# A change to a kernel

A Trainium2 kernel in Tile. Each change is traced through the code before it is run; then its result is given, and at the end why.

## The reference

~~~python
import math
import jax, jax.numpy as jnp
from jax import lax
import numpy as np
D_MODEL = 2048
BATCH = 1
SEQ = 512
DEPTH = 1
N_META = 16
BLOCK_Q = 128
SB_HEADS = 8
SB_HEAD_DIM = 128
SB_WIDTH = SB_HEADS * SB_HEAD_DIM
DIFF_HEADS = 8
DIFF_QK_DIM = 64
DIFF_V_DIM = 2 * DIFF_QK_DIM
DIFF_QK_WIDTH = DIFF_HEADS * 2 * DIFF_QK_DIM
DIFF_WIDTH = DIFF_HEADS * DIFF_V_DIM
MIX_WIDTH = SB_WIDTH + DIFF_WIDTH
IN_SIZES = (SB_WIDTH, SB_WIDTH, SB_WIDTH, SB_WIDTH,
            DIFF_QK_WIDTH, DIFF_QK_WIDTH, DIFF_WIDTH, DIFF_WIDTH)
IN_WIDTH = 4 * SB_WIDTH + 2 * DIFF_QK_WIDTH + 2 * DIFF_WIDTH
ROPE_THETA = 500000.0
ROT_DIM = DIFF_QK_DIM // 4
RMS_EPS = 1e-6
SUBLN_EPS = 1e-5
kernel_name = "hybrid_stickbreak_diffattn_layer"
def rms_norm(x, w, eps=RMS_EPS):
    xf = x.astype(jnp.float32)
    y = xf * lax.rsqrt(jnp.mean(xf * xf, axis=-1, keepdims=True) + eps)
    return (y * w.astype(jnp.float32)).astype(x.dtype)
def lambda_init_for(layer):
    return 0.8 - 0.6 * math.exp(-0.3 * layer)
def partial_rope(x, cos, sin):
    half = ROT_DIM // 2
    c = cos[None, :, None, None, :]
    s = sin[None, :, None, None, :]
    x1 = x[..., :half]
    x2 = x[..., half:ROT_DIM]
    return jnp.concatenate([x1 * c - x2 * s, x2 * c + x1 * s, x[..., ROT_DIM:]], axis=-1)
def stick_breaking_block(q, k, v, q_pos, k_pos):
    z = jnp.einsum('bhqd,bhkd->bhqk', q, k) / math.sqrt(q.shape[-1])
    mask = k_pos[None, :] < q_pos[:, None]
    log_beta = jax.nn.log_sigmoid(z)
    log_keep = jnp.where(mask, jax.nn.log_sigmoid(-z), 0.0)
    tail = lax.cumsum(log_keep, axis=3, reverse=True) - log_keep
    a = jnp.where(mask, jnp.exp(log_beta + tail), 0.0)
    return jnp.einsum('bhqk,bhkd->bhqd', a, v)
def diff_attention_block(q, k, v, lam, q_pos, k_pos):
    s = jnp.einsum('bhcqd,bhckd->bhcqk', q, k) / math.sqrt(q.shape[-1])
    mask = k_pos[None, :] <= q_pos[:, None]
    p = jax.nn.softmax(jnp.where(mask, s, -jnp.inf), axis=-1)
    w = p[:, :, 0] - lam * p[:, :, 1]
    return jnp.einsum('bhqk,bhkd->bhqd', w, v)
def setup_inputs(seed: int = 0) -> dict:
    key = jax.random.key(seed)
    ks = jax.random.split(key, 13)
    f32 = jnp.float32
    x = jax.random.normal(ks[0], (BATCH, SEQ, D_MODEL), f32)
    meta = jax.random.normal(ks[1], (N_META, D_MODEL), f32)
    norm_w = 1.0 + 0.02 * jax.random.normal(ks[2], (DEPTH, D_MODEL), f32)
    w_in = jax.random.normal(ks[3], (DEPTH, D_MODEL, IN_WIDTH), f32) * D_MODEL ** -0.5
    q_norm_w = 1.0 + 0.02 * jax.random.normal(ks[4], (DEPTH, DIFF_QK_DIM), f32)
    k_norm_w = 1.0 + 0.02 * jax.random.normal(ks[5], (DEPTH, DIFF_QK_DIM), f32)
    lambda_q1 = 0.1 * jax.random.normal(ks[6], (DEPTH, DIFF_QK_DIM), f32)
    lambda_k1 = 0.1 * jax.random.normal(ks[7], (DEPTH, DIFF_QK_DIM), f32)
    lambda_q2 = 0.1 * jax.random.normal(ks[8], (DEPTH, DIFF_QK_DIM), f32)
    lambda_k2 = 0.1 * jax.random.normal(ks[9], (DEPTH, DIFF_QK_DIM), f32)
    subln_w = 1.0 + 0.02 * jax.random.normal(ks[10], (DEPTH, DIFF_V_DIM), f32)
    w_out = jax.random.normal(ks[11], (DEPTH, MIX_WIDTH, D_MODEL), f32) * MIX_WIDTH ** -0.5
    return {"x": x, "meta": meta, "norm_w": norm_w, "w_in": w_in,
            "q_norm_w": q_norm_w, "k_norm_w": k_norm_w,
            "lambda_q1": lambda_q1, "lambda_k1": lambda_k1,
            "lambda_q2": lambda_q2, "lambda_k2": lambda_k2,
            "subln_w": subln_w, "w_out": w_out}
def reference(x, meta, norm_w, w_in, q_norm_w, k_norm_w, lambda_q1, lambda_k1,
              lambda_q2, lambda_k2, subln_w, w_out):
    f32 = jnp.float32
    b, seq = x.shape[0], x.shape[1]
    h = jnp.concatenate(
        [jnp.broadcast_to(meta[None].astype(x.dtype), (b, N_META, D_MODEL)), x], axis=1)
    t_all = h.shape[1]
    pos = jnp.arange(t_all, dtype=f32)
    inv_freq = ROPE_THETA ** (-jnp.arange(0, ROT_DIM, 2, dtype=f32) / ROT_DIM)
    ang = pos[:, None] * inv_freq[None, :]
    cos, sin = jnp.cos(ang), jnp.sin(ang)
    split_at = list(np.cumsum(IN_SIZES)[:-1])
    real_blocks = [(N_META + i * BLOCK_Q, N_META + (i + 1) * BLOCK_Q)
                   for i in range(seq // BLOCK_Q)]
    for l in range(DEPTH):
        last = l == DEPTH - 1
        q_start = N_META if last else 0
        blocks = ([] if last else [(0, N_META)]) + real_blocks
        lam_init = lambda_init_for(l)
        u = rms_norm(h, norm_w[l])
        proj = jnp.einsum('btd,de->bte', u, w_in[l])
        sb_q, sb_k, sb_v, sb_g, df_q, df_k, df_v, df_g = jnp.split(proj, split_at, axis=-1)
        def heads(t, n, d):
            return t.reshape(b, t.shape[1], n, d).transpose(0, 2, 1, 3).astype(f32)
        sbq = heads(sb_q[:, q_start:], SB_HEADS, SB_HEAD_DIM)
        sbk = heads(sb_k, SB_HEADS, SB_HEAD_DIM)
        sbv = heads(sb_v, SB_HEADS, SB_HEAD_DIM)
        dq = df_q.reshape(b, t_all, DIFF_HEADS, 2, DIFF_QK_DIM).astype(f32)
        dk = df_k.reshape(b, t_all, DIFF_HEADS, 2, DIFF_QK_DIM).astype(f32)
        dq = partial_rope(rms_norm(dq, q_norm_w[l]), cos, sin).transpose(0, 2, 3, 1, 4)
        dk = partial_rope(rms_norm(dk, k_norm_w[l]), cos, sin).transpose(0, 2, 3, 1, 4)
        dq = dq[:, :, :, q_start:]
        dv = heads(df_v, DIFF_HEADS, DIFF_V_DIM)
        lam = (jnp.exp(jnp.sum(lambda_q1[l].astype(f32) * lambda_k1[l].astype(f32)))
               - jnp.exp(jnp.sum(lambda_q2[l].astype(f32) * lambda_k2[l].astype(f32)))
               + lam_init)
        sb_outs, df_outs = [], []
        for (a, e) in blocks:
            q_pos = jnp.arange(a, e)
            k_pos = jnp.arange(e)
            qa, qe = a - q_start, e - q_start
            sb_outs.append(stick_breaking_block(
                sbq[:, :, qa:qe], sbk[:, :, :e], sbv[:, :, :e], q_pos, k_pos))
            df_outs.append(diff_attention_block(
                dq[:, :, :, qa:qe], dk[:, :, :, :e], dv[:, :, :e], lam, q_pos, k_pos))
        t_q = t_all - q_start
        sb_o = jnp.concatenate(sb_outs, axis=2).transpose(0, 2, 1, 3).reshape(b, t_q, SB_WIDTH)
        df_o = jnp.concatenate(df_outs, axis=2).transpose(0, 2, 1, 3)
        df_o = (rms_norm(df_o, subln_w[l], SUBLN_EPS) * (1.0 - lam_init)).reshape(b, t_q, DIFF_WIDTH)
        mixed = jnp.concatenate(
            [sb_o * jax.nn.silu(sb_g[:, q_start:].astype(f32)),
             df_o * jax.nn.silu(df_g[:, q_start:].astype(f32))], axis=-1).astype(h.dtype)
        y = jnp.einsum('bte,ed->btd', mixed, w_out[l])
        h = jnp.concatenate([h[:, :q_start], h[:, q_start:] + y], axis=1)
    return h[:, N_META:]
_drawn_inputs = setup_inputs
def setup_inputs(seed=0):
    import zlib
    import numpy as np
    out = dict(_drawn_inputs(seed))
    spreads = {}
    factors = {'norm_w': 3.761,
     'q_norm_w': 8.0,
     'k_norm_w': 8.0,
     'lambda_q1': 6.971,
     'lambda_k2': 8.0,
     'subln_w': 22.897}
    for name, (base, spread) in spreads.items():
        noise = np.random.default_rng([zlib.crc32(name.encode()), seed]).standard_normal(out[name].shape)
        drawn = base * np.exp(spread * noise) if base else spread * noise
        out[name] = __import__('jax').numpy.asarray(drawn.astype(out[name].dtype))
    for name, factor in factors.items():
        out[name] = (out[name] * factor).astype(out[name].dtype)
    return out
~~~

## The kernel

This version passes the check below. Parts that the changes do not touch are left out, as marked.

~~~python
import math
from contextlib import ExitStack
import numpy as np
import concourse.bacc as bacc
import concourse.bass as bass
import concourse.tile as tile
from concourse import mybir
from concourse.bass_utils import run_bass_kernel_spmd
F32 = mybir.dt.float32
F32R = mybir.dt.float32r
BF16 = mybir.dt.bfloat16
AF = mybir.ActivationFunctionType
ALU = mybir.AluOpType
AX = mybir.AxisListType
P = 128
META = 16
SEQ = 512
T = META + SEQ
QH = SEQ // 2
MH = META // 2
TH = QH + MH
KT = 16
NH = 8
NB = SEQ // P
# ... lines 25 to 31 stand in the diff
SUB_EPS = 1e-5
NEG = -1.0e30
SB_SCALE = 1.0 / math.sqrt(128.0)
DF_SCALE = 1.0 / 8.0
LAM_INIT = 0.8 - 0.6 * math.exp(-0.3 * 0)
C_ID, C_MSB, C_MDF, C_BLK, C_ONE = 0, 128, 256, 384, 512
C_COS = 640
C_SIN = C_COS + T
C_COL = C_SIN + T
C_N = C_COL + 8
M_NW, M_QW, M_KW, M_SW, M_LAM = 0, 16, 17, 18, 19
# ... lines 43 to 50 stand in the diff
        o += [("d_kv", h, 40 + h, 48 + h), ("d_qg", h, 32 + h, 56 + h)]
        o += [("s_kv", h, 8 + h, 16 + h), ("s_qg", h, h, 24 + h)]
    return o
def out_pairs():
    return [("o", 2 * i, 2 * i, 2 * i + 1) for i in range(8)]
def mix_order():
    return [e for h in range(NH) for e in (8 + h, h)]
def build(nc, tc, ctx, hT, win, wpl, xT, prm, cst, out):
    V, S, G, PE = nc.vector, nc.scalar, nc.gpsimd, nc.tensor
    hp = tc.high_priority
    cp = ctx.enter_context(tc.tile_pool(name="cp", bufs=1))
    up = ctx.enter_context(tc.tile_pool(name="up", bufs=1))
    wp = ctx.enter_context(tc.tile_pool(name="wp", bufs=1))
    ap_ = ctx.enter_context(tc.tile_pool(name="ap", bufs=1))
    ww = ctx.enter_context(tc.tile_pool(name="ww", bufs=1))
    sp = ctx.enter_context(tc.tile_pool(name="sp", bufs=1))
    pp = ctx.enter_context(tc.tile_pool(name="pp", bufs=2, space=bass.MemoryType.PSUM))
    dp = ctx.enter_context(tc.tile_pool(name="dp", bufs=1, space=bass.MemoryType.DRAM))
    def ps_at(name):
        return pp.tile([P, 1024], F32, tag="at", name=name)
    def ps_pj(name):
        return pp.tile([P, 512], F32, tag="pj", name=name, bufs=4)
    def st_tile(name):
        return ww.tile([P, T], F32, tag="st", name=name, bufs=5)
    def w1_tile(name, dt=F32):
        return ww.tile([P, T], dt, tag="w1", name=name, bufs=2)
    def w3_tile(name, dt=F32):
        return ww.tile([P, T], dt, tag="w3", name=name, bufs=1)
    def sh_tile(name):
        return ww.tile([P, T], F32, tag="sh", name=name)
    half = lambda t: t.rearrange("p (c n) -> p c n", c=2)
    def place(t, c, q):
        return [(t[:, META + c * QH:META + (c + 1) * QH], slice(0, QH))] + (
            [] if q else [(t[:, c * MH:(c + 1) * MH], slice(QH, TH))])
    half_ps = lambda t: t.rearrange("p (c n) -> p c n", c=2)[:, :, :TH]
    def split(hi, lo, src):
        S.activation(hi, src, AF.Copy)
        V.tensor_tensor(lo, src, hi.bitcast(F32), op=ALU.subtract)
    nc.scalar.preload_act_table_set("natural_log_exp_and_others")
    pr = cp.tile([P, M_LAM], F32, name="pr")
    nc.scalar.dma_start(pr, prm[:, :M_LAM])
    plan = pairs() + out_pairs()
# ... lines 93 to 99 stand in the diff
            nc.sync.dma_start(t, wpl[s])
        else:
            t = wp.tile([P, H, P], F32, tag="wr", name=f"wr{s}{which}", bufs=4)
            nc.sync.dma_start(t, win[s, QUADS.index(which)])
        raw[s, which] = t
    def w_loads(s):
        for which in (*QUADS, "pl") if s < len(plan) else ():
            w_load(s, which)
    def w_split(src, nm):
        n = src.shape[1]
        hi = wp.tile([P, 4, P], F32R, tag="wh", name=nm + "_h", bufs=5)[:, :n]
# ... lines 111 to 118 stand in the diff
            E = {"s1": G, "s2": G, "s4": V, "s3": V}[which] if s == 0 else G
            with hp(offset=600):
                E.tensor_tensor(raw[s, o][:, u], raw[s, x][:, u], raw[s, y][:, u], op=op)
    def w_prep(s, which, u=None, summed=False):
        for v in UNITS if u is None else (UNITS[u],):
            if which == "pl":
                v = slice(0, 2 * NP)
            elif not summed:
                w_sum(s, which, v)
            src = raw[s, SUMS[which][0] if which in SUMS else which]
            with hp(offset=600):
                wops.setdefault((s, which), []).append((v, *w_split(src[:, v], f"w{s}{which}{v.start}")))
            if which == "pl":
# ... lines 132 to 140 stand in the diff
    us = {k: tuple(up.tile([P, T], F32R, name=f"u{x}{k}") for x in "hl") for k in range(F, KT)}
    ut = [tuple(up.tile([P, 7, TH], F32R, name=f"ut{x}{k}") for x in "hl") for k in range(H)]
    def operands(k, x, y, n, E):
        hl = [t[:, :, :n] for t in ut[k]]
        xs, ys = half(x), half(y)
        split(*(t[:, B11] for t in hl), xs[:, 0])
        split(*(t[:, B21:B22 + 1] for t in hl), ys)
        for o, p, q in ((xs[:, 0], xs[:, 1], xs[:, 0]), (xs[:, 1], ys[:, 1], xs[:, 1]),
                        (ys[:, 1], ys[:, 1], xs[:, 0]), (ys[:, 0], ys[:, 0], ys[:, 1])):
            E.tensor_tensor(o, p, q, op=ALU.subtract)
        split(*(t[:, T1:T3 + 1] for t in hl), xs)
        split(*(t[:, T4:T2 + 1] for t in hl), ys)
    nw = lambda k: pr[:, M_NW + k:M_NW + k + 1]
    ones_in = ap_.tile([P, P], F32, tag="ath0", name="ones_in")
    V.memset(ones_in, 1.0 / 2048.0)
    cos_t = cp.tile([P, T], F32, name="cos_t")
    sin_t = cp.tile([P, T], F32, name="sin_t")
    rstd = cp.tile([P, T], F32, name="rstd")
    ps = ps_at("ps_ms")
    msv = half_ps(ps)
    hts = []
    for pool, tag, n in ((ww, "st", 5), (ww, "w1", 2), (ww, "w3", 1), (ww, "sh", 1), (sp, "vh", 1), (sp, "vl", 1)):
        hts += [pool.tile([P, T], F32, tag=tag, name=f"h_{tag}{j}", bufs=n) for j in range(n)]
    for pool, tag in ((sp, "sdk"), (ap_, "a")):
        t = pool.tile([P, 3, T], F32, tag=tag, name="h_" + tag)
        hts += [t[:, j] for j in range(3)]
    order_h = [k + j for k in range(H) for j in (0, H)] + list(range(F, KT))
    ht = dict(zip(order_h, hts))
    def h_load(k):
        nc.sync.dma_start(ht[k], hT[k])
    for j, k in enumerate(order_h):
        h_load(k)
        if j in (3, 5, 6, 7, 15):
            w_load(0, (*QUADS, "pl")[(3, 5, 6, 7, 15).index(j)])
    for j, k in enumerate(order_h):
        t = (cos_t, sin_t, rstd)[j % 3]
        if j in ():
            G.tensor_tensor(t, ht[k], ht[k], op=ALU.mult)
        else:
            S.activation(t, ht[k], AF.Square)
        for c in range(2):
            PE.matmul(msv[:, c], ones_in, t[:, c * TH:(c + 1) * TH], start=(j == 0), stop=(j == KT - 1))
        if k >= F:
            hi, lo = us[k]
            S.activation(hi, ht[k], AF.Copy, scale=nw(k))
            V.scalar_tensor_tensor(lo, ht[k], nw(k), hi.bitcast(F32), op0=ALU.mult, op1=ALU.subtract)
            continue
        V.tensor_scalar(ht[k], ht[k], nw(k), None, op0=ALU.mult)
# ... lines 189 to 198 stand in the diff
    nc.sync.dma_start(cols, cst[:, C_COL:C_COL + 8])
    nc.sync.dma_start(cos_t, cst[:, C_COS:C_COS + T])
    nc.sync.dma_start(sin_t, cst[:, C_SIN:C_SIN + T])
    blk64, e0, one128 = cols[:, 0:2], cols[:, 2:3], cols[:, 4:6]
    stage = st_tile("stage")[:, :512]
    nc.sync.dma_start(stage, cst[:, P:640])
    idb = cp.tile([P, P], BF16, name="idb")
    V.tensor_copy(idb, ident)
    msb = cp.tile([P, P], BF16, name="msb")
    V.tensor_copy(msb, stage[:, C_MSB - P:C_MSB])
    mdf = cp.tile([P, P], BF16, name="mdf")
    V.tensor_copy(mdf, stage[:, C_MDF - P:C_MDF])
    ones = cp.tile([P, 8], F32, name="ones")
    one = [ones[:, j:j + 1] for j in range(4)].pop
    ones_t = one()
    V.memset(ones_t, 1.0)
    mhalf = cp.tile([P, 2 * NKB], F32, name="mhalf")
    V.memset(mhalf, -0.5)
    t = w1_tile("rin_t")
    ms = w3_tile("rin_ms")
    for c in range(2):
        for dst, sl in place(ms, c, False):
            V.tensor_scalar(dst, msv[:, c, sl], EPS, None, op0=ALU.add)
    S.activation(t, ms, AF.Ln)
    S.activation(rstd, t, AF.Exp, scale=-0.5)
    G.tensor_tensor(t, rstd, rstd, op=ALU.mult)
    V.tensor_tensor(t, ms, t, op=ALU.mult)
    V.tensor_scalar(t, t, -0.5, 1.5, op0=ALU.mult, op1=ALU.add)
# ... lines 227 to 234 left out
    ps = ps_at("ps_rq")
# ... lines 236 to 245 left out
    V.tensor_tensor(rq2, rq, rq, op=ALU.mult)
    V.tensor_tensor(rk2, rk, rk, op=ALU.mult)
    nlam = one()
    lt = st_tile("lt")
    nc.sync.dma_start(lt[:, 128:384], prm[:, M_LAM:])
    lv = lt[:, 128:384].rearrange("p (a b d) -> p a b d", a=2, b=2)
    lt = lt[:, :128].rearrange("p (a d) -> p a d", a=2)
    ld = ones[:, 4:6]
    le = ones[:, 6:8]
    V.tensor_tensor(lt, lv[:, :, 0, :], lv[:, :, 1, :], op=ALU.mult)
    V.tensor_reduce(ld, lt, axis=AX.X, op=ALU.add)
    S.activation(le, ld, AF.Exp)
    V.tensor_tensor(nlam, le[:, 1:2], le[:, 0:1], op=ALU.subtract)
    V.tensor_scalar(nlam, nlam, -LAM_INIT, None, op0=ALU.add)
    qw8 = one()
    V.tensor_scalar(qw8, pr[:, M_QW:M_QW + 1], DF_SCALE, None, op0=ALU.mult)
    kw = pr[:, M_KW:M_KW + 1]
    sw8 = one()
    V.tensor_scalar(sw8, pr[:, M_SW:M_SW + 1], 1.0 - LAM_INIT, None, op0=ALU.mult)
    ops = {"s": us, "t": ut}
    def mm(o, w, u, start, stop, more=False):
        PE.matmul(o, w[0], u[0], start=start, stop=False, skip_group_check=more)
        PE.matmul(o, w[0], u[1], start=False, stop=False, skip_group_check=more)
        PE.matmul(o, w[1], u[0], start=False, stop=stop, skip_group_check=more)
    def product(o, ws, b, start=True, stop=True, more=False, u=None):
        m = o.shape[1]
        for v, *w in ws if u is None else (ws[u],):
# ... lines 273 to 348 stand in the diff
    G.memset(a_all, 0.0)
    a_t = [a_all[:, at_off[i]:at_off[i] + P * (i + 2)] for i in range(NB)]
    def v_tiles(raw_v, nm):
        G.tensor_tensor(raw_v, raw_v, rstd, op=ALU.mult)
        pt = ps_at(nm + "_pt")
        for b in range(NKB):
            m = min(P, T - b * P)
            PE.transpose(pt[:m, b * P:(b + 1) * P], raw_v[:, b * P:b * P + m], ident)
        vh = sp.tile([P, NKB, P], F32R, tag="vh", name=nm + "_vh")
        vl = sp.tile([P, NKB, P], F32R, tag="vl", name=nm + "_vl")
        pv = pt[:, :NKB * P].rearrange("p (b n) -> p b n", b=NKB)
        split(vh[:, :4], vl[:, :4], pv[:, :4])
        split(vh[:META, 4], vl[:META, 4], pv[:META, 4])
        return vh, vl
    def gate(g, nm, w_tile):
        gf = g[:, META:]
        G.tensor_tensor(gf, gf, rstd[:, META:], op=ALU.mult)
        sg = w_tile(nm + "_sg")[:, :SEQ]
        S.activation(sg, gf, AF.Sigmoid)
        G.tensor_tensor(gf, gf, sg, op=ALU.mult)
        return gf
    def s_views(ps, i):
        n = META + P * (i + 1)
        if n <= 512:
            return n, ps[:, :n], [(ps[:, :max(n, 256)], slice(0, max(n, 256)))], ps[:, n - P:n]
        v = half_ps(ps)
# ... lines 375 to 381 stand in the diff
            at = [ps_at(f"{nm}_at{j}") for j in range(2)]
        def turned(b):
            i0 = max(b - 1, 0)
            if last:
                pt = (at[0][:, :SEQ], at[1][:, :SEQ], at[1][:, SEQ:])[b % 3]
            else:
                pt = ps_at(f"{nm}_at{b}")[:, :SEQ]
            kk = P if b < 4 else META
            for i in range(i0, NB):
                PE.transpose(pt[:kk, i * P:(i + 1) * P], a_t[i][:, b * P:b * P + kk], ident)
            q0 = starts[b]
            h, l = (ap_.tile([P, SEQ - starts[b % 2]], F32R, tag=f"at{x}{b % 2}",
                             name=f"{nm}_a{x}{b}")[:kk, :SEQ - q0] for x in "hl")
            d = max(i0 * P, q0)
            split(h[:, d - q0:], l[:, d - q0:], pt[:kk, d:])
            if d > q0:
                for t in (h, l):
                    G.memset(t[:, :d - q0].bitcast(F32), 0.0)
            ops.append((b, kk, h, l))
# ... lines 401 to 407 stand in the diff
            qs = slice(starts[b], SEQ)
            for n_, (x, y) in enumerate(((vh, h), (vh, l), (vl, h))):
                PE.matmul(po[:, qs], x[:kk, b], y[:kk], start=(b == 0 and n_ == 0),
# ... lines 411 to 418 stand in the diff
    def mixed(e, gs):
        if e in order[-2:]:
            hi, lo = us[order.index(e)]
            split(half(hi)[:, :, :QH], half(lo)[:, :, :QH], half(gs))
        else:
            nc.sync.dma_start(mixed_d[e], gs)
    def sb_keys(hd, rk_, kst):
        nm = f"sb{hd}"
        yield 0.5
        G.tensor_tensor(rk_, rk_, rstd, op=ALU.mult)
        sk = sp.tile([P, 2, T], F32R, tag="sdk", name=nm + "_sk")
        split(sk[:, 0], sk[:, 1], rk_)
        kst.append(sk)
    def sb_head(hd, kst, rv, rq_, rg):
        nm = f"sb{hd}"
        sk = kst[0]
        kh, kl = sk[:, 0], sk[:, 1]
        qh, ql = (sp.tile([P, SEQ], F32R, tag=f"dq{j}", name=f"{nm}_q{j}") for j in range(2))
        split(qh, ql, rq_[:, META:])
        yield 2
        for i in range(NB):
            n, view, spans, diag = s_views(ps_at(f"{nm}_s{i}"), i)
            qs = slice(i * P, (i + 1) * P)
            for j, (o, cs) in enumerate(spans):
                PE.matmul(o, qh[:, qs], kh[:, cs], start=True, stop=False)
                if j == len(spans) - 1:
                    PE.matmul(diag, idb, msb, start=False, stop=False)
                PE.matmul(o, qh[:, qs], kl[:, cs], start=False, stop=False)
                PE.matmul(o, ql[:, qs], kh[:, cs], start=False, stop=True)
            keep = w1_tile(f"{nm}_k{i}")[:, :n]
            beta = w3_tile(f"{nm}_b{i}")[:, :n]
            S.activation(sview(keep, i), view, AF.Sigmoid, scale=nrqs[:, i:i + 1])
            S.activation(sview(beta, i), view, AF.Sigmoid, scale=rqs[:, i:i + 1])
            run = sh_tile(f"{nm}_r{i}")[:, :n]
            V.tensor_tensor_scan(run[:, ::-1], keep[:, ::-1], ones_t.to_broadcast([P, n]), 1.0,
                                 op0=ALU.mult, op1=ALU.mult)
            V.tensor_tensor(a_t[i][:, :n - 1], beta[:, :n - 1], run[:, 1:], op=ALU.mult)
            V.memset(a_t[i][:, n - 1:n], 0.0)
# ... lines 457 to 467 stand in the diff
        mixed(hd, gs)
        yield 1
    lo_half, hi_half = slice(0, 64), slice(64, 128)
    halves = (lo_half, hi_half)
    def rope(x, ts, nm):
        n = ts.stop - ts.start
        sh = sh_tile(nm + "_sh")[:, :n]
        V.stream_shuffle(sh, x, SHUF)
        G.tensor_tensor(sh, sh, sin_t[:, ts], op=ALU.mult)
        G.tensor_tensor(x, x, cos_t[:, ts], op=ALU.mult)
        V.tensor_tensor(x, x, sh, op=ALU.add)
    def small(nb, nm):
        return sp.tile([P, nb, 2], F32, tag="sm", name=nm, bufs=4)
    def rows_rsqrt(ms, nb, scale, scale2, eps, nm):
        bc = [P, nb, 2]
        m, r = small(nb, nm + "_m"), small(nb, nm + "_r")
        if scale2 is None:
            V.tensor_scalar(m, ms, eps, None, op0=ALU.add)
        else:
            V.tensor_tensor(m, ms, scale2.unsqueeze(2).to_broadcast(bc), op=ALU.mult)
            V.tensor_scalar(m, m, eps, None, op0=ALU.add)
        G.tensor_tensor(r, m, mhalf[:, :2 * nb].rearrange("p (a c) -> p a c", c=2), op=ALU.pow)
        if scale is not None:
            V.tensor_tensor(r, r, scale.unsqueeze(2).to_broadcast(bc), op=ALU.mult)
        return r
    def diff_q(hd, q, qst):
        nm = f"df{hd}"
        qf = q[:, META:]
        qsq = w1_tile(nm + "_qsq")[:, :SEQ]
        S.activation(qsq, qf, AF.Square)
        S.activation(qf, qf, AF.Copy, scale=qw8)
        yield 1.5
        pm = ps_at(nm + "_qm")
# ... lines 501 to 503 left out
        rope(qf, slice(META, T), nm + "_q")
        for c in range(2):
            t = sp.tile([P, SEQ], F32R, tag=f"dq{c}", name=f"{nm}_qs{c}")
            h = halves[c]
            S.activation(t[h], qf[h], AF.Copy)
            V.tensor_tensor(t[halves[1 - c]], qf[h], t[h].bitcast(F32), op=ALU.subtract)
            qst.append(t)
        qst.append(r)
        yield 4
    def diff_k(hd, k, kst):
        nm = f"df{hd}"
        ksq = w1_tile(nm + "_ksq")
        S.activation(ksq, k, AF.Square)
        S.activation(k, k, AF.Copy, scale=kw)
        yield 1.5
        pm = ps_at(nm + "_km")
# ... lines 520 to 523 left out
        G.memset(mk, 1.0)
# ... lines 525 to 531 left out
        bc = w3_tile(nm + "_bc")
        for c in range(2):
            nc.sync.dma_start(bc[halves[c]], rd[c:c + 1, :].to_broadcast([64, T]))
        rope(k, slice(0, T), nm + "_k")
# ... lines 536 to 538 left out
        for c in range(2):
            th, h = dk[:, c], halves[c]
            S.activation(th[h], k[h], AF.Copy)
            V.tensor_tensor(tl[h], k[h], th[h].bitcast(F32), op=ALU.subtract)
            V.tensor_copy(th[halves[1 - c]], th[h].bitcast(F32))
        kst.append(dk)
        yield 1
    def diff_head(hd, kst, rv, rq_, rg):
        nm = f"df{hd}"
        qst = []
        yield from diff_q(hd, rq_, qst)
        rqn = qst.pop()
        dk = kst[0]
        for i in range(NB):
            qs = slice(i * P, (i + 1) * P)
            pts = []
            sums = sp.tile([P, 2], F32, tag="sums", name=f"{nm}_sum{i}", bufs=2)
            for c in range(2):
                n, view, spans, diag = s_views(ps_at(f"{nm}_s{i}{c}"), i)
                for j, (o, cs) in enumerate(spans):
                    PE.matmul(o, qst[c][:, qs], dk[:, c, cs], start=True, stop=False)
                    if j == len(spans) - 1:
                        PE.matmul(diag, idb, mdf, start=False, stop=False)
                    PE.matmul(o, qst[c][halves[c], qs], dk[halves[c], 2, cs], start=False, stop=True)
                mxn = sp.tile([P, 1], F32, tag="mxn", name=f"{nm}_mx{i}{c}", bufs=4)
                V.tensor_reduce(mxn, view, axis=AX.XY if i == 3 else AX.X, op=ALU.max, negate=True)
                V.tensor_tensor(mxn, mxn, rqn[:, i, c:c + 1], op=ALU.mult)
                pt = (w1_tile, w3_tile)[c](f"{nm}_p{i}{c}")[:, :n]
                S.activation(sview(pt, i), view, AF.Exp, bias=mxn, scale=rqn[:, i, c:c + 1],
                             accum_out=sums[:, c:c + 1])
                pts.append(pt)
            rec = sp.tile([P, 2], F32, tag="rec", name=f"{nm}_rec{i}", bufs=2)
            V.reciprocal(rec, sums)
            cf = sp.tile([P, 1], F32, tag="cf", name=f"{nm}_cf{i}", bufs=2)
# ... lines 573 to 585 stand in the diff
        yield 2
        pm = ps_at(nm + "_om")
        for i in range(NB):
            PE.matmul(pm[:, 2 * i:2 * i + 2], osq[:, i * P:(i + 1) * P], one128, start=True, stop=True)
        r = rows_rsqrt(pm[:, 0:8].rearrange("p (a c) -> p a c", c=2), NB, None, None, SUB_EPS, nm + "_o")
        rd = dp.tile([1, SEQ], F32, tag="ro", name=nm + "_ro", bufs=2)
        nc.sync.dma_start(rd.rearrange("o (b p) -> p (o b)", p=P), r[:, :, 0])
        bc = w3_tile(nm + "_bo")[:, :SEQ]
        nc.sync.dma_start(bc, rd.to_broadcast([P, SEQ]))
        V.scalar_tensor_tensor(gs, gs, sw8, bc, op0=ALU.mult, op1=ALU.mult)
        while hd == NH - 1 and not projected:
            yield 1
        mixed(8 + hd, gs)
        yield 1
    class Pace:
        def __init__(self):
            self.gen, self.left = None, 0.0
        def start(self, gen):
            self.drain()
            self.gen, self.left = gen, 0.0
        def tick(self, n=1.0):
            self.left -= n
            while self.gen is not None and self.left <= 0:
                x = next(self.gen, None)
                if x is None:
                    self.gen = None
                else:
                    self.left += x
        def drain(self):
            while self.gen is not None:
# ... lines 616 to 634 stand in the diff
        pace.start((diff_head if kind == "d_kv" else sb_head)(hd, kst, *res[1:]))
    for k in range(H):
        t = wp.tile([P, 2, SEQ], F32, tag="wr", name=f"mr{k}", bufs=4)
        for j in range(2):
            nc.sync.dma_start(t[:, j], mixed_d[order[k + j * H]])
        operands(k, t[:, 0], t[:, 1], QH, (V, G, V, G, V, G, V)[k])
    w_loads(last_in + 1)
    for _ in range(3):
# ... lines 643 to 649 stand in the diff
        xr = [st_tile(f"xr{s}_{e}")[:, :SEQ] for e in range(2)]
# ... lines 651 to 659 stand in the diff
def constants():
    c = np.zeros((P, C_N), np.float32)
    r = np.arange(P)
    c[:, C_ID:C_ID + P] = np.eye(P)
    c[:, C_MSB:C_MSB + P] = np.where(r[None, :] >= r[:, None], NEG, 0.0)
    c[:, C_MDF:C_MDF + P] = np.where(r[None, :] > r[:, None], NEG, 0.0)
    c[:, C_BLK:C_BLK + P] = np.where(r[None, :] // 64 == r[:, None] // 64, 1.0 / 64.0, 0.0)
    c[:, C_ONE:C_ONE + P] = 1.0 / 128.0
    inv = (np.float32(500000.0) ** (-np.arange(0, 16, 2, dtype=np.float32) / np.float32(16))).astype(np.float32)
    ang = np.arange(T, dtype=np.float32)[None, :] * inv[:, None]
    cos, sin = np.cos(ang).astype(np.float32), np.sin(ang).astype(np.float32)
    c[:, C_COS:C_COS + T] = 1.0
    for b in (0, 64):
        c[b:b + 8, C_COS:C_COS + T] = cos
        c[b + 8:b + 16, C_COS:C_COS + T] = cos
        c[b:b + 8, C_SIN:C_SIN + T] = -sin
        c[b + 8:b + 16, C_SIN:C_SIN + T] = sin
    c[:64, C_COL] = 1.0 / 64.0
    c[64:, C_COL + 1] = 1.0 / 64.0
    c[0, C_COL + 2] = 1.0
    c[:, C_COL + 4:C_COL + 6] = 1.0 / 128.0
    return c
def kernel(x, meta, norm_w, w_in, q_norm_w, k_norm_w, lambda_q1, lambda_k1,
           lambda_q2, lambda_k2, subln_w, w_out):
    f = lambda a: np.asarray(a)
    x, meta, w_in, w_out = f(x), f(meta), f(w_in), f(w_out)
    rows = [x[0, :QH], meta[:MH], x[0, QH:], meta[MH:]]
    hT = np.ascontiguousarray(np.concatenate(rows, 0).T.reshape(KT, P, T))
    w4 = w_in[0].reshape(KT, P, 64, P)
    o4 = w_out[0].reshape(KT, P, 16, P)[mix_order()]
    plan = [(w4, e) for _, _, *e in pairs()] + [(o4, e) for _, _, *e in out_pairs()]
# ... lines 691 to 697 stand in the diff
    wp = wp.reshape(len(plan), P, 2 * NP, P)
    xT = np.ascontiguousarray(x[0].T.reshape(16, P, SEQ))
    lam = np.concatenate([f(a).reshape(64) for a in (lambda_q1, lambda_k1, lambda_q2, lambda_k2)])
    prm = np.concatenate([
        f(norm_w)[0].reshape(KT, P).T,
        np.tile(f(q_norm_w)[0], 2)[:, None],
        np.tile(f(k_norm_w)[0], 2)[:, None],
        f(subln_w)[0][:, None],
        np.broadcast_to(lam[None, :], (P, 256))], axis=1)
    prm = np.ascontiguousarray(prm)
    arrays = {"in_hT": hT, "in_win": wi, "in_wpl": wp, "in_xT": xT,
              "in_prm": prm, "in_cst": constants()}
    nc = bacc.Bacc("TRN2", target_bir_lowering=False, num_devices=1)
    args = [nc.dram_tensor(n, a.shape, mybir.dt.from_np(a.dtype), kind="ExternalInput").ap()
            for n, a in arrays.items()]
    out = nc.dram_tensor("out_0_dram", (2048, SEQ), F32, kind="ExternalOutput").ap()
    with tile.TileContext(nc, schedule_with_timeline_sim=True) as tc, ExitStack() as ctx:
        build(nc, tc, ctx, *args, out)
    r = run_bass_kernel_spmd(nc, [arrays], core_ids=[0])
    return np.ascontiguousarray(r.results[0]["out_0_dram"].T).reshape(1, SEQ, 2048)
~~~

## The check

Each version is built for the chip and then run in the instruction-level simulator with its race detector on. The run must end, and the outputs must be finite and agree with the reference within bounds. A version can fail by a data race, a semaphore race, a deadlock, NaN or inf, wrong values, a read of memory that it has not written, or a refusal by the build. The simulator fills memory that was never written with NaN and refuses most reads of bytes that still belong to an earlier tile. Tile gives a tile its slot at its first write; tiles of one tag take their slots in the order in which the code first writes them, while other ready work may be reordered; a deadlock over slots is found when the kernel is built.

## Change 1, to the kernel above

~~~diff
--- before.py
+++ after.py
@@ -25,7 +25,7 @@
 NKB = 5
 H = 7
 F = 2 * H
-PACE = 0.27
+PACE = 0.23
 NP = KT - F
 UNITS = (slice(0, 4), slice(4, H))
 EPS = 1e-6
@@ -43,8 +43,8 @@
 M_N = 19 + 256
 SHUF = [(j + 8) if j < 8 else (j - 8) if j < 16 else j for j in range(32)]
 B11, B21, B22, T1, T3, T4, T2 = range(7)
-STEPS = (("c", "a22", T4), ("a", "a11", B11), ("d", "s1", T1), ("b", "a12", B21),
-         ("a", "s2", T2), ("e", "s4", B22), ("a", "s3", T3))
+STEPS = (("a", "a11", B11), ("d", "s1", T1), ("a", "s2", T2), ("g", "s3", T3),
+         ("b", "a12", B21), ("c", "a22", T4), ("e", "s4", B22))
 def pairs():
     o = []
     for h in range(NH):
@@ -93,7 +93,7 @@
     last_in = len(pairs()) - 1
     raw = {}
     wops = {}
-    QUADS = ("a22", "a11", "a21", "a12")
+    QUADS = ("a11", "a21", "a22", "a12")
     def w_load(s, which):
         if which == "pl":
             t = wp.tile([P, 2 * NP, P], F32, tag="wp", name=f"wp{s}")
@@ -111,8 +111,8 @@
         lo = wp.tile([P, 4, P], F32R, tag="wl", name=nm + "_l", bufs=5)[:, :n]
         split(hi, lo, src)
         return hi, lo
-    SUMS = {"s1": ("a22", "a21", "a22", ALU.add), "s2": ("a22", "a22", "a11", ALU.subtract),
-            "s4": ("a12", "a12", "a22", ALU.subtract), "s3": ("a21", "a11", "a21", ALU.subtract)}
+    SUMS = {"s1": ("a21", "a21", "a22", ALU.add), "s2": ("a11", "a21", "a11", ALU.subtract),
+            "s3": ("a21", "a22", "a11", ALU.subtract), "s4": ("a12", "a12", "a11", ALU.subtract)}
     def w_sum(s, which, u):
         if which in SUMS:
             o, x, y, op = SUMS[which]
@@ -132,9 +132,9 @@
                 break
     def preps():
         for s in range(1, len(plan)):
-            while (s, "a22") not in raw:
+            while (s, "a11") not in raw:
                 yield
-            for which in [x for _, x, _ in STEPS] + ["pl"]:
+            for which in ("a11", "s1", "s2", "s3", "a12", "pl", "a22", "s4"):
                 w_prep(s, which)
                 yield
     ahead = preps()
@@ -189,10 +189,11 @@
         if k >= H:
             operands(k - H, ht[k - H], ht[k], TH, (V, G, V, G, V, G, V)[k - H])
         if k - H == 1:
-            for which in ("a22", "a11", "s1", "a12"):
-                w_prep(0, which, 0)
-            w_sum(0, "s2", UNITS[0])
-            w_prep(0, "s4", 0)
+            for which in ("a11", "s1", "s2", "s3", "a12", "a22", "s4"):
+                if which == "s2":
+                    w_sum(0, "s2", UNITS[0])
+                else:
+                    w_prep(0, which, 0)
     ident = cp.tile([P, P], F32, name="ident")
     nc.sync.dma_start(ident, cst[:, C_ID:C_ID + P])
     cols = cp.tile([P, 8], F32, name="cols")
@@ -273,76 +274,82 @@
             for k in range(v.start, v.stop):
                 mm(o, [x[:, k - v.start] for x in w], [x[:, b, :m] for x in ut[k]],
                    start and k == 0, stop and k == H - 1, more)
-            yield v.stop - v.start
+                yield
     def plain(o, e, c, ws, more):
         m = o.shape[1]
         for k in range(NP):
             mm(o, [x[:, e * NP + k] for x in ws[0][1:]], [x[:, c * TH:c * TH + m] for x in us[F + k]],
                False, more or k == NP - 1, more)
-        yield NP
+            yield
     def proj_pair(s, dst, base=None, wait=None):
         n = TH if plan[s][0][2:] == "kv" else QH
         banks = {}
         def bank(x):
             if x not in banks:
-                banks[x] = (ps_at if s == 0 and x == "e" else ps_pj)(f"pj{s}{x}")[:, :n]
+                if s == 0 and x in "ec":
+                    t = ps_at("pj0")
+                    banks["e"], banks["c"] = t[:, :n], t[:, 512:512 + n]
+                else:
+                    banks[x] = ps_pj(f"pj{s}{x}")[:, :n]
             return banks[x]
-        def copied(x, *add):
+        def copied(x):
             t = wp.tile([P, TH], F32, tag="ev", name=f"ev{s}_{x}", bufs=4)[:, :n]
             with hp(offset=600):
-                S.activation(t, bank(x[0]), AF.Copy)
-                for y in add:
-                    G.tensor_tensor(t, t, y, op=ALU.add)
+                S.activation(t, bank(x), AF.Copy)
             return t
+        def add(x, y):
+            with hp(offset=600):
+                G.tensor_tensor(x, x, y, op=ALU.add)
         def final(x, e, c, y):
+            yield from plain(bank(x), e, c, wops[s, "pl"], x == "g")
+            if base:
+                y = base(e, c)
             with hp(offset=600):
                 for d, sl in dst(e, c):
                     V.tensor_tensor(d, bank(x)[:, sl], y[:, sl], op=ALU.add)
-        def based(e, c):
-            return () if base is None else (base(e, c),)
-        read = {}
         if s == 0:
             for x, which, b in STEPS:
-                if which not in ("s2", "s3"):
+                if which != "s2":
                     yield from product(bank(x), wops[s, which], b, True, False, False, 0)
-        else:
-            w_loads(s + 1) if s != last_in else None
-        for j, (x, which, b) in enumerate(STEPS):
-            last = x in "ad"
+        elif s != last_in:
+            w_loads(s + 1)
+        for x, which, b in STEPS:
+            more = which == "s2"
             if s == 0:
-                if which in ("s2", "s3"):
-                    w_prep(s, which, summed=which == "s2")
-                else:
-                    w_prep(s, which, 1)
+                if more:
+                    w_prep(s, which, 0, True)
+                w_prep(s, which, 1)
                 if which == "a12":
-                    w_sum(s, "s2", UNITS[1])
-                if j == len(STEPS) - 1:
                     w_prep(s, "pl")
-                    w_loads(1)
-                    next(ahead)
-                    next(ahead)
-                    next(ahead)
-            more = which in ("s2", "s3")
             whole = s > 0 or more
-            yield from product(bank(x), wops[s, which], b, whole and not more, last, more, None if whole else 1)
-            if s > 0:
-                next(ahead, None)
+            yield from product(bank(x), wops[s, which], b, whole and not more, x in "agd", more, None if whole else 1)
+            next(ahead, None)
             if which == "a11":
-                read["m1"] = copied("a1", *based(0, 0))
+                m1 = copied(x)
+                if base:
+                    add(base(0, 0), m1)
             elif which == "s1":
-                read["m5"] = copied("d")
+                m5 = copied(x)
+            elif which == "s3":
+                m7 = copied(x)
+                add(m7, u2)
+                if base:
+                    add(base(1, 0), m7)
             elif which == "s2":
-                read["u2"] = copied("a2", read["m5"], *based(0, 1))
+                u2 = copied(x)
+                add(m5, u2)
                 if base:
-                    with hp(offset=600):
-                        G.tensor_tensor(read["m5"], read["m5"], base(1, 1), op=ALU.add)
-            elif which == "s3":
-                read["u3"] = copied("a3", *based(1, 0))
+                    add(base(0, 1), m5)
+                    add(base(1, 1), m5)
+            elif wait is None:
+                yield from final(x, *{"b": (0, 0, m1), "e": (0, 1, m5), "c": (1, 0, m7)}[x])
+            if s == 0 and which == "s3":
+                w_loads(1)
         if wait:
             yield from wait()
-        for x, e, c, y in (("b", 0, 0, "m1"), ("e", 0, 1, "u2"), ("c", 1, 0, "u3"), ("a", 1, 1, "m5")):
-            yield from plain(bank(x), e, c, wops[s, "pl"], x == "a")
-            final(x, e, c, read[y])
+            for x, e, c, y in (("b", 0, 0, m1), ("e", 0, 1, m5), ("c", 1, 0, m7)):
+                yield from final(x, e, c, y)
+        yield from final("g", 1, 1, m5)
         next(ahead, None)
     at_off = [0, 256, 640, 1152]
     a_all = ap_.tile([P, 1792], F32, tag="a", name="a_all")
@@ -375,7 +382,7 @@
         return n, v, [(v[:, c], slice(c * TH, (c + 1) * TH)) for c in range(2)], v[:, 1, TH - P:]
     def sview(t, i):
         return t if i < 3 else half(t)
-    def pv_product(vh, vl, nm, res, last=False):
+    def pv_product(vh, vl, nm, res, gate, last=False):
         starts = [0, 112, 240, 256, 256]
         ops = []
         if last:
@@ -401,7 +408,7 @@
         turned(0)
         yield 1.3
         turned(1)
-        yield 1.3
+        yield 2
         po = at[0][:, SEQ:] if last else ps_pj(nm + "_o")
         for n in range(NKB):
             b, kk, h, l = ops[n]
@@ -411,8 +418,10 @@
                           stop=(b == NKB - 1 and n_ == 2))
             if n + 2 < NKB:
                 turned(n + 2)
-            yield 1.3
-        res.append(po)
+            if n == 1:
+                gs = gate()
+            yield 1.1
+        res += [po, gs]
     mixed_d = [dp.tile([P, SEQ], F32, tag=f"mix{e}", name=f"mixd{e}") for e in range(16)]
     order = mix_order()
     projected = []
@@ -457,11 +466,10 @@
             yield 1.5 if i < 3 else 2.5
         vh, vl = v_tiles(rv, nm)
         yield 1
-        gs = gate(rg, nm, w1_tile)
         res = []
         last = hd == NH - 1
-        yield from pv_product(vh, vl, nm, res, last)
-        po = res[0]
+        yield from pv_product(vh, vl, nm, res, lambda: gate(rg, nm, w1_tile), last)
+        po, gs = res
         V.tensor_tensor(gs, po, gs, op=ALU.mult)
         while hd == NH - 1 and not projected:
             yield 1
@@ -573,13 +581,12 @@
             V.tensor_tensor(cf, rec[:, 1:2], nlam, op=ALU.mult)
             V.tensor_scalar(pts[0], pts[0], rec[:, 0:1], None, op0=ALU.mult)
             V.scalar_tensor_tensor(a_t[i][:, :n], pts[1], cf, pts[0], op0=ALU.mult, op1=ALU.add)
-            yield (2.2, 3.3, 2.5, 2.5)[i]
+            yield (2.2, 3.3, 2.5, 4.5)[i]
         vh, vl = v_tiles(rv, nm)
         yield 1
-        gs = gate(rg, nm, w3_tile)
         res = []
-        yield from pv_product(vh, vl, nm, res)
-        po = res[0]
+        yield from pv_product(vh, vl, nm, res, lambda: gate(rg, nm, w3_tile))
+        po, gs = res
         osq = w1_tile(nm + "_osq")[:, :SEQ]
         S.activation(osq, po, AF.Square)
         V.tensor_tensor(gs, po, gs, op=ALU.mult)
@@ -616,19 +623,19 @@
                 self.left = 0
                 self.tick()
     pace, early = Pace(), Pace()
-    def step(n, *paces):
+    def step(*paces):
         for p in paces:
-            p.tick(n * PACE)
+            p.tick(PACE)
     for s in range(0, last_in + 1, 2):
         kind, hd = plan[s][0], plan[s][1]
         kst = []
         res = [st_tile(f"o{s}{x}") for x in "ab"]
-        for n in proj_pair(s, lambda e, c: place(res[e], c, False)):
-            step(n, pace)
+        for _ in proj_pair(s, lambda e, c: place(res[e], c, False)):
+            step(pace)
         early.start((diff_k if kind == "d_kv" else sb_keys)(hd, res[0], kst))
         res += [st_tile(f"o{s + 1}{x}") for x in "ab"]
-        for n in proj_pair(s + 1, lambda e, c: place(res[2 + e], c, True)):
-            step(n, early, pace)
+        for _ in proj_pair(s + 1, lambda e, c: place(res[2 + e], c, True)):
+            step(early, pace)
         early.drain()
         if s + 1 == last_in:
             projected.append(s)
@@ -643,7 +650,7 @@
         next(ahead)
     def last_head():
         while pace.gen is not None:
-            yield 1
+            yield
     for s in range(last_in + 1, len(plan)):
         last = s == len(plan) - 1
         rows = plan[s][2:]
@@ -651,9 +658,9 @@
         for t, r in zip(xr, rows):
             nc.sync.dma_start(t, xT[r])
         part = lambda e, c: half(xr[e])[:, c]
-        for n in proj_pair(s, lambda e, c: [(part(e, c), slice(0, QH))], part,
+        for _ in proj_pair(s, lambda e, c: [(part(e, c), slice(0, QH))], part,
                            last_head if s == last_in + 1 else None):
-            step(n, pace)
+            step(pace)
         for t, r in zip(xr, rows):
             for c in range(2) if last else (slice(0, 2),):
                 nc.sync.dma_start(half(out[r * P:(r + 1) * P])[:, c], half(t)[:, c])
@@ -691,7 +698,7 @@
     wi = np.empty((len(plan), 4, P, H, P), np.float32)
     wp = np.empty((len(plan), P, 2, NP, P), np.float32)
     for s, (w, es) in enumerate(plan):
-        for q, (e, c) in enumerate(((1, 1), (0, 0), (1, 0), (0, 1))):
+        for q, (e, c) in enumerate(((0, 0), (1, 0), (1, 1), (0, 1))):
             wi[s, q] = w[c * H:(c + 1) * H, :, es[e], :].transpose(1, 0, 2)
         for e in range(2):
             wp[s, :, e] = w[F:, :, es[e], :].transpose(1, 0, 2)
~~~

### Trace

1. Hunks in order.
 - `PACE` goes from 0.27 to 0.23.
 - `STEPS` is reordered, with a new bank "g" for s3.
 - `QUADS` is reordered (host order too, last hunk).
 - `SUMS` now writes a21 and a11 in place of a22.
 - `preps` waits for "a11" and has a new order, with pl sixth.
 - The s=0 early block preps six unit-0 operands (tags wh/wl, 5 slots).
 - `product` and `plain` yield once per k.
 - `proj_pair`: s=0 puts "e" and "c" in one "at" tile. `copied` and `add` are split, the finals are interleaved, and `next(ahead, None)` follows every step.
 - `pv_product` calls `gate` at n=1 and returns `[po, gs]`.
 - The head yields change, and `step(*paces)` drops its count.

2. Host order. `QUADS` a11,a21,a22,a12 meets `((0, 0), (1, 0), (1, 1), (0, 1))`. Index q holds output half e and contraction half c, so q=1 is (1,0)=a21 and q=2 is (1,1)=a22. The two lists agree.

3. Algebra.
 - Moving side, from `operands`: T1=B12-B11, T3=B22-B12, T2=B22-T1, T4=B21-T2.
 - Stationary side: s1 makes a21=A21+A22. s2 makes a11=s1-A11. s3 makes a21=A22-s2=A11-A21. s4 makes a12=A12-s2. These are Winograd's S1 to S4.
 - Bank a: M1, then M1+M6=u2. `add(m5, u2)` gives U4 and `add(m7, u2)` gives U3.
 - C11=b+m1. C12=e+m5. C21=c+m7, where T4 carries the sign. C22=g+m5=M7+U4. All four are right, plus the plain part.

4. Are raw quadrants overwritten before their split? In `preps` the a11 split precedes the s2 sum, the s1 split precedes the s3 sum, a22 is never overwritten, and a12 is split before s4. In the s=0 block for unit 0 the s2 sum runs (`w_sum(0, "s2", UNITS[0])`) before s3. The later `w_prep(s, which, 0, True)` splits a11, which still holds S2. Unit 1 goes a11, s1, s2 (summed by `w_prep(s, which, 1)`), s3, a12, a22, s4. The values hold.

5. Are operands recorded in `wops` before `product` indexes them?
 - At s=0, nexts after a11,s1,s2,s3 idle, because `w_loads(1)` comes after the s3 step. After a12,a22,s4 and at the end they prepare 1.a11, 1.s1, 1.s2, 1.s3.
 - At s=1, nexts after a11,s1,s2,s3 give a12, pl, a22, s4, each before its use. pl precedes final b. The next four serve s=2.
 - At `last_in` the last four idle. The three explicit nexts then give a11,s1,s2 of the first output pair, and the step nexts give s3, a12, pl, a22, s4 in time.
 - For s=0, pl is prepared inside the a12 step, before its final.

6. Is PSUM enough? pj has 4 one-bank slots and at has 2 two-bank slots, 8 banks in all.
 - s=0: a,d,g,b in pj. `t[:, :n]` and `t[:, 512:512 + n]` with n=264 start on separate banks, so one start flag does not clear the other.
 - s≥1: a,d,g,b,c,e over 4 slots. d frees after m5, a after u2, b after its final. With a head's `po` held, three slots remain, and g plus two suffices.
 - With `wait`, g,b,c,e fill four. The last head takes `po` from `at[0]`, so pj is not asked for a fifth.

7. Accumulation flags. Bank a: s2 has start False and skip_group_check, and the read follows `stop`. Bank g: s3 starts and stops, m7 is copied, then `plain` adds with start False and `more` True. The Trainium skill's PSUM page says that a matmul without the first flag accumulates where the written bit is set. s3's matmuls set those columns, and no other group starts in g's bank. Banks b,c,e stay open and close in `plain` at k=NP-1.

8. Suspicion: six unit-0 splits on five wh slots. The sixth, s4 u0, needs a11 u0 released, meaning its matmuls for the four k done. Those need ut[0..3], bank a in pj and the a11 split, none of which depends on s4. `operands` is other ready work that may be scheduled past the waiting split. Unit-0 matmuls run a11,s1,s3,a12,a22,s4, the order of the splits. No cycle.

9. Suspicion: the crossing at s=0. After a12 the wh order is pl0, 1.a11 (2), a22u1, 1.s1 (2), s4u1.
 - With pl0, 1.a11 and 1.s1 holding all five, s4u1 waits. pl0 is used by finals e and g, and final e follows s4. So 1.a11 must be multiplied before s=0's s4.
 - Can it? It needs a free pj slot, which banks d and a of s=0 leave after m5 and u2, and ut, which is complete. It is ready, and its matmuls free two wh slots.
 - 1.s1 needs raw 1.a22. That takes a wr slot: a21(0) frees after s3u1, a22(0) after a22u1, a11(0) after the s4u1 sum. The sum is in place in raw and needs no wh slot.
 - No cycle, though it leans on work being reordered across the pair boundary.

10. wh in later pairs: pl is followed by a22 (2) and s4 (2), exactly five. All five can be held together, and s+1 operands come after s4(s). No cycle.

11. ev: m1,m5,u2,m7 fill four. u2 frees at `add(m7, u2)` and, in input pairs, m1 at final b, m7 at final c, m5 at final g; in output pairs m1, m7 and m5 free at their last `add`. Each next-pair tile meets one of these.

12. Output pairs: base(0,0) gets m1, base(0,1) and base(1,1) get U4, base(1,0) gets U3. `final` replaces y by `base(e, c)` and adds the bank in place, n=256 on both sides. Adds are SBUF on GpSimd, which never touches PSUM here; `copied` reads PSUM on ScalarE.

13. Pacing. 57 steps × 0.23 is 13.1 per projection. A diff head reaches i=3 at about 1.5+4+2.2+3.3+2.5=13.5, near where `sb_keys` claims "sdk". If it claims first, it waits for the i=3 matmuls while holding only its key tile, which they do not need. An sb head ends its scores before `diff_k` starts. Part of `diff_k` is left out and is not guessed at.

14. `gate` at n=1 always runs (NKB=5). It reads rg and rstd, both written earlier. Its w1 or w3 tile is used up inside `gate`, and `po, gs = res` gets two entries.

15. Weighing. No value, flag or name fault was found. The riskiest place is step 9, closed by pj's order and by `banks["e"], banks["c"]` leaving 1.a a free slot; a slot deadlock is the residual risk. The forecast is a pass.

Verdict before the run: it passes the check (chance of passing: 77 in 100).

### Result

The version passed the check.

## Why change 1 passed

A near version gave wrong values:

~~~text
output 0 (1, 512, 2048): relative error 1.414e+00 (under 2e-2 is asked for); farthest at (0, 301, 1902): -117.9873046875 for 153.1798553466797
~~~

From that version to this one:

~~~diff
--- before.py
+++ after.py
@@ -26,5 +26,5 @@
 H = 7
 F = 2 * H
-PACE = 0.27
+PACE = 0.23
 NP = KT - F
 UNITS = (slice(0, 4), slice(4, H))
@@ -409,5 +409,5 @@
         yield 1.3
         turned(1)
-        yield 1.3
+        yield 2
         po = at[0][:, SEQ:] if last else ps_pj(nm + "_o")
         for n in range(NKB):
@@ -421,5 +421,5 @@
             if n == 1:
                 gs = gate()
-            yield 1.3
+            yield 1.1
         res += [po, gs]
     mixed_d = [dp.tile([P, SEQ], F32, tag=f"mix{e}", name=f"mixd{e}") for e in range(16)]
@@ -582,5 +582,5 @@
             V.tensor_scalar(pts[0], pts[0], rec[:, 0:1], None, op0=ALU.mult)
             V.scalar_tensor_tensor(a_t[i][:, :n], pts[1], cf, pts[0], op0=ALU.mult, op1=ALU.add)
-            yield (2.2, 3.3, 2.5, 2.5)[i]
+            yield (2.2, 3.3, 2.5, 4.5)[i]
         vh, vl = v_tiles(rv, nm)
         yield 1
@@ -699,5 +699,5 @@
     wp = np.empty((len(plan), P, 2, NP, P), np.float32)
     for s, (w, es) in enumerate(plan):
-        for q, (e, c) in enumerate(((1, 1), (0, 0), (1, 0), (0, 1))):
+        for q, (e, c) in enumerate(((0, 0), (1, 0), (1, 1), (0, 1))):
             wi[s, q] = w[c * H:(c + 1) * H, :, es[e], :].transpose(1, 0, 2)
         for e in range(2):
~~~

The place where it could most easily break is the host's packing order. `w_load` fetches `win[s, QUADS.index(which)]`, so the position of a name in `QUADS` must match position q in the loop that fills `wi`. The change makes `QUADS` `("a11", "a21", "a22", "a12")`. The host line `enumerate(((0, 0), (1, 0), (1, 1), (0, 1)))`, with (e, c) as output half and contraction half, writes A11, A21, A22, A12 in that order.

The near version kept `((1, 1), (0, 0), (1, 0), (0, 1))`. Its `QUADS` was already the new one, since the printed difference leaves that line untouched, so the tile called a11 held A22, a21 held A11 and a22 held A21; only a12 was right. Every Winograd sum, and every product but that of a12, was then built from permuted blocks in every projection. All blocks have the same shape and are finite, so nothing but the comparison could object. The message fits: relative error 1.414, about the square root of 2, as for an output unrelated to the reference and of like size.

The other differing lines are `PACE` and yield weights; they move only when generators advance. The deciding rule, that both lists share one order, comes from the code.

On a chip. No chip run of this version is shown, and a pass in the simulator leaves that open.

The trace in hindsight. Step 2 decided it: it paired the two lists position by position, and the near version failed in exactly that host line.

The count in step 13, "57 steps × 0.23 is 13.1 per projection", holds: seven products of 7 and four plains of 2 give 49 + 8 yields, and 57 × 0.23 = 13.11. Pair 0 has the same count: six products split 4 + 3 give 42, s2 gives 7 and the plains give 8. 

Step 9 leaned on reordering across the pair boundary, a guess the successful build settles for the slots. Step 13 left part of `diff_k` open because its lines are left out; the run settles that too.

To carry over. When a change reorders a list of block names that indexes a packed input, check position by position that the host code packing that input uses the same order, since blocks of equal shape give only wrong values.
